# A change to a kernel

A Trainium2 kernel in raw Bass. Each change is traced through the code before it is run; then its result is given, and at the end why.

## The inputs

From the reference program:

~~~python
D_MODEL = 1024
BATCH = 1
SEQ = 1024
DEPTH = 1
DEC_BATCH = 8
DEC_SEQ = 1
PAST_LEN = 1024
PAGE_SIZE = 128
MIX_WIDTH = D_MODEL
FOX_HEADS = 8
FOX_HEAD_DIM = 64
FOX_WIDTH = FOX_HEADS * FOX_HEAD_DIM
GDN_HEADS = 4
GDN_HEAD_DIM = 128
GDN_WIDTH = GDN_HEADS * GDN_HEAD_DIM
GDN_CONV = 4
GDN_CHUNK = 64
FFN_DIM = 2816
FFN_CONV = 3
Q_BLOCK = 128
EPS = 1e-6
NEG_BIG = -1e30
FORGET_BIAS_INIT = 2.0
IN_SECTIONS = (FOX_WIDTH, FOX_WIDTH, FOX_WIDTH, FOX_HEADS,
               GDN_WIDTH, GDN_WIDTH, GDN_WIDTH, GDN_HEADS, GDN_HEADS, GDN_WIDTH)
IN_WIDTH = sum(IN_SECTIONS)
SPLIT_POINTS = tuple(sum(IN_SECTIONS[:i + 1]) for i in range(len(IN_SECTIONS) - 1))
GDN_QKV_SPLIT = (GDN_WIDTH, 2 * GDN_WIDTH)
kernel_name = 'fox_gdn_parallel_heads_convffn_step'
~~~

The reference program's inputs, by name, type and shape:

~~~text
x_prompt: float32 [1, 1024, 1024]
x_sample: float32 [8, 1, 1024]
cache_k: float32 [1, 80, 128, 8, 64]
cache_v: float32 [1, 80, 128, 8, 64]
cache_logf: float32 [1, 80, 128, 8]
state_gdn: float32 [1, 8, 4, 128, 128]
state_gdn_conv: float32 [1, 8, 3, 1536]
state_ffn_conv: float32 [1, 8, 2, 2816]
page_table: int32 [8, 8]
norm_mix: float32 [1, 1024]
w_in: float32 [1, 1024, 3600]
b_forget: float32 [1, 8]
gdn_a_log: float32 [1, 4]
gdn_dt_bias: float32 [1, 4]
w_gdn_conv: float32 [1, 4, 1536]
gdn_out_norm: float32 [1, 128]
w_out: float32 [1, 1024, 1024]
norm_ffn: float32 [1, 1024]
w_up: float32 [1, 1024, 5632]
w_ffn_conv: float32 [1, 3, 2816]
b_ffn_conv: float32 [1, 2816]
w_down: float32 [1, 2816, 1024]
norm_final: float32 [1024]
~~~

## The kernel

This version passes the check below. Parts that the changes do not touch are left out, as marked.

~~~python
from contextlib import ExitStack
import concourse.bass as bass
from concourse import mybir
ALU = mybir.AluOpType
ACT = mybir.ActivationFunctionType
AX = mybir.AxisListType
F32 = mybir.dt.float32
F32R = mybir.dt.float32r
I32 = mybir.dt.int32
RMAX = bass.bass_isa.ReduceOp.max
ds = bass.ds
P = 128
D = 1024
KC = D // P
SEQ = 1024
NBLK = SEQ // P
DEC = 8
# ... lines 18 to 20 left out
FH, FD = 8, 64
FW = FH * FD
GH, GD = 4, 128
GW = GH * GD
PAGES = 8
# ... lines 26 to 35 left out
SCALE = FD ** -0.5
LN_GSCALE = -0.5 * 4.852030263919617
EARLY_PAGES, POOL_PAGES = 28, 20
STEPS = 4
R_F, R_A, R_B, GROWS = 0, 32, 64, 96
# ... lines 41 to 49 left out
        self.sem = sem
        self.mixer_sem = mixer_sem
        self.sb = sb
        self.ps = ps
# ... lines 54 to 58 left out
        self.ones = ones
# ... lines 60 to 74 left out
        self.page_ids = page_ids
# ... lines 76 to 83 left out
def program(nc, t):
# ... lines 85 to 88 left out
    def mixer_sem(name):
        mixer_sems.append(nc.alloc_semaphore(name))
        return mixer_sems[-1]
# ... lines 92 to 95 left out
    def sb(name, shape, dt=F32, scope=None):
        return (scope or stack).enter_context(nc.sbuf_tensor(name, shape, dt))
    with stack:
        ps = stack.enter_context(nc.psum_tensor("ps", [P, 8, 512], F32))
# ... lines 100 to 104 left out
        ones = sb("ones", [P, P])
# ... lines 106 to 118 left out
        page_ids = sb("page_ids", [1, DEC * PAGES], I32)
# ... lines 120 to 125 left out
        with ExitStack() as act_scope:
            v.allocate_act("h1", act_scope)
            setup(nc, t, v, past_loaded)
            with ExitStack() as scope:
                tiles = Tiles(t, v, scope)
# ... lines 131 to 139 left out
    pe.matmul(out, w_hi, a_hi, start=first, stop=False)
    pe.matmul(out, w_hi, a_lo, start=False, stop=False)
    return pe.matmul(out, w_lo, a_hi, start=False, stop=last)
def load_pages(eng, v, t, loaded, first, end):
    with eng.Fori(first, end) as n:
        page = eng.value_load(v.page_ids[0:1, ds(n, 1)], min_val=0, max_val=t["cache_logf"].shape[1] - 1)
# ... lines 146 to 149 left out
        def sb(name, shape, dt=F32):
            return v.sb(name, shape, dt, scope)
# ... lines 152 to 161 left out
        ps = v.ps
# ... lines 163 to 169 left out
        S = norm_signals(v.mixer_sem, "n0")
# ... lines 171 to 341 left out
def gates(nc, t, v, past_loaded, tiles):
    with ExitStack() as scope:
        def sb(name, shape, dt=F32):
            return v.sb(name, shape, dt, scope)
        w_raw = sb("wg_raw", [P, KC, FH + 2 * GH])
        w_hi = sb("wg_hi", [P, KC, GROWS], F32R)
        w_lo = sb("wg_lo", [P, KC, GROWS], F32R)
# ... lines 349 to 353 left out
        ps = v.ps
        w_loaded, b_loaded = v.mixer_sem("wg_loaded"), v.mixer_sem("gbias_loaded")
        prepared, bias_set = v.mixer_sem("g_prepared"), v.mixer_sem("g_bias_zeroed")
        split_hi, split_lo = v.mixer_sem("wg_split_hi"), v.mixer_sem("wg_split_lo")
        summed, y_ready, mag_ready = v.mixer_sem("g_summed"), v.mixer_sem("g_y_ready"), v.mixer_sem("g_mag_ready")
        coef_ready, gate_ready, beta_ready = v.mixer_sem("g_coef_ready"), v.mixer_sem("g_gate_ready"), v.mixer_sem("g_beta_ready")
        run_ready, turned, sel_ready = v.mixer_sem("g_run_ready"), v.mixer_sem("g_turned"), v.mixer_sem("g_sel_ready")
        dec_done, gates_out, stored, eg_done, dec_copied = v.mixer_sem("g_dec_done"), v.mixer_sem("g_gates_out"), v.mixer_sem("g_stored"), v.mixer_sem("g_eg_done"), v.mixer_sem("g_dec_copied")
        w_view = t["w_in"][0].rearrange("(k p) n -> p k n", p=P)
# ... lines 363 to 365 left out
        def _(sp):
            sp.dma_start(w_raw[:, :, 0:FH], w_view[:, :, C_FF:C_FF + FH]).then_inc(w_loaded, 16)
            sp.dma_start(w_raw[:, :, FH:], w_view[:, :, C_GA:C_GA + 2 * GH]).then_inc(w_loaded, 16)
# ... lines 369 to 382 left out
        def _(pool):
# ... lines 384 to 396 left out
            pool.memset(w_lo[:].bitcast(F32), 0.0)
            pool.drain()
            pool.drain().then_inc(prepared, 1)
            for i in range(5):
                tiles.split_lo(pool, i)
# ... lines 402 to 416 stand in the diff
            act.activation(mag[:], mag[:], ACT.Exp, scale=-1.0)
            act.wait_ge(b_loaded, 48)
            act.activation(coef[R_A:R_A + 32, :], coef[R_A:R_A + 32, :], ACT.Exp).then_inc(coef_ready, 1)
# ... lines 420 to 424 left out
            act.activation(gate[R_B:R_B + 32, :], gate[R_B:R_B + 32, :], ACT.Exp).then_inc(beta_ready, 1)
            tiles.evacuate_fox(act, 0, 2)
            act.wait_ge(dec_copied, 1)
            act.activation(v.dec_gates[:, 0], v.dec_gates[:, 0], ACT.Exp).then_inc(eg_done, 1)
# ... lines 429 to 431 left out
        def _(pe):
            pe.wait_ge(split_lo, 1)
# ... lines 434 to 447 left out
            pe.matmul(ps[:, 2, 0:P], v.ones[0:GROWS, :], dsel[:], start=True, stop=True).then_inc(dec_done, 1)
# ... lines 449 to 459 left out
        def _(dve):
# ... lines 461 to 463 left out
            ins.then_inc(split_lo, 1)
# ... lines 465 to 483 left out
            for r, n in ((R_F, FH), (R_A, GH), (R_B, GH)):
# ... lines 485 to 489 left out
                else:
                    at = 64 if r == R_A else 96
# ... lines 492 to 516 left out
    def __init__(self, sem, per=0):
        self.sem, self.per = sem, per
def need(eng, c, j, n):
    value = j * c.per + n
    if value > 0:
        eng.wait_ge(c.sem, value)
# ... lines 523 to 525 left out
NTILES = 28
# ... lines 527 to 542 left out
        for k, (slot, pos) in enumerate(PIECE_PLACE):
# ... lines 544 to 547 left out
def ring_counts(pieces):
    at, r = {}, 0
# ... lines 550 to 554 left out
        for slot in range(-1, NBLK):
# ... lines 556 to 565 left out
    return at
# ... lines 567 to 569 left out
    return r % 2 if r < EARLY_PIECES else 5 + r % 2
# ... lines 571 to 582 stand in the diff
        self.piece_out = v.mixer_sem("m_piece_out")
# ... lines 584 to 598 stand in the diff
            pe.wait_ge(self.w_split_lo, n + 1)
        if r >= 2:
            pe.wait_ge(self.piece_out, r - 1)
        for k in range(KC):
            mm = split_piece(pe, v.ps[:, ring_bank(r), 0:GRP], self.w_hi[:, n % 2, k], self.w_lo[:, n % 2, k],
                             v.hi[:, k, g * GRP:(g + 1) * GRP], v.lo[:, k, g * GRP:(g + 1) * GRP],
                             k, k == 0, k == KC - 1)
        mm.then_inc(self.piece_done, 1)
# ... lines 607 to 614 stand in the diff
    def evacuate_fox(self, act, n, g):
        r = RING_AT["w", n, g]
        dst = {"v": self.vT, "k": self.kT, "q": self.qT}[kind_of(n)[0]]
        act.wait_ge(self.piece_done, r + 1)
        act.activation(dst[:, g * GRP:(g + 1) * GRP], self.v.ps[:, ring_bank(r), 0:GRP], ACT.Copy).then_inc(self.piece_out, 1)
# ... lines 620 to 626 left out
NROUND = len(ROUND_AT)
# ... lines 628 to 633 stand in the diff
            return v.sb(name, shape, dt, scope)
        ps = v.ps
        qT, kT, vT = tiles.qT, tiles.kT, tiles.vT
# ... lines 637 to 644 left out
        ck_row = sb("ck_row", [P, 2, SEQ])
# ... lines 646 to 652 stand in the diff
        kv_dec = sb("kv_dec", [DEC, 2, P])
# ... lines 654 to 670 stand in the diff
        dec_mix = sm(2 * DEC).rearrange("p (n b) -> p n b", n=2)
        conv_j = sm(3 * 28).rearrange("p (y n) -> p y n", y=3)
        def count(name, per):
            return Count(v.mixer_sem("m_" + name), per)
        piece_done, piece_out = tiles.piece_done, tiles.piece_out
        nat_turned, nat_out, nat_stored = count("nat_turned", 1), count("nat_out", 2), count("nat_stored", 64)
        dec_cols, self_done, kv_out = count("dec_cols", 1), count("self_done", 1), count("kv_out", 1)
        q_wide_done, q_wide_out = count("q_wide_done", 1), count("q_wide_out", 2)
        ck_loaded, diag_ready = count("ck_loaded", 16), count("diag_ready", NBLK)
        qk_done, scored = count("qk_done", 2 * NROUND), count("scored", 2 * NROUND)
        expd, p_turned = count("expd", 2 * NBLK), count("p_turned", 2 * NBLK)
        p_out_a, p_out_b = count("p_out_a", COPIES), count("p_out_b", COPIES)
# ... lines 683 to 694 stand in the diff
        tail_out, tail_stored = count("tail_out", 1), count("tail_stored", 32)
        y_stored = [count(f"gdn_stored{y}", 16) for y in range(4)]
        ext_zeroed = v.mixer_sem("m_ext_zeroed")
        ctx_copied = v.mixer_sem("m_ctx_copied")
        passed = {e: v.mixer_sem("m_passed_" + e) for e in ("dve", "pool", "sp")}
        def settle(eng, name):
            eng.sem_inc(passed[name], 1)
        NP_ = t["cache_k"].shape[1]
        def evacuated(eng, kind, j):
            eng.wait_ge(piece_out, RING_AT["w", tile_of(kind, j), NG - 1] + 1)
        block = scope.enter_context(nc.Block())
# ... lines 706 to 723 stand in the diff
                sp.dma_start(ck_row[:], v.gate_dram[R_F + 2 * j:R_F + 2 * j + 2, :].unsqueeze(0).broadcast_to([P, 2, SEQ])).then_inc(ck_loaded.sem, 16)
            def store_mix(j):
                need(sp, normed, j, 1)
                settle(sp, "sp")
                sp.dma_start(v.mix_dram[j][:, 0:SEQ], mix_out).then_inc(mix_stored.sem, 16)
            def store_dec(j):
                need(sp, dec_out, j, 1)
# ... lines 731 to 761 stand in the diff
        @block.tensor
        def _(pe):
            def project(j, slot, pos):
                for n, g in PIECES.get((j, slot, pos), ()):
                    tiles.project(pe, n, g)
            def l2_sums(j, y):
                need(pe, sq_ready, j, y + 1)
                for part in range(NG):
                    r, w = RING_AT["l2", j, y] + part, CONV // NG
                    pe.wait_ge(piece_out, r - 1)
                    pe.matmul(ps[:, ring_bank(r), 0:w], v.ones[:], sqr[:, part * w:(part + 1) * w], start=True, stop=True).then_inc(piece_done, 1)
# ... lines 773 to 787 left out
            def turn_probs(j, i, h):
                need(pe, expd, j, 2 * i + h + 1)
                at = copy_out_at(i, h)
# ... lines 791 to 801 left out
            def weigh_values(j, i):
# ... lines 803 to 805 left out
                if i == 0 and j:
                    need(pe, normed, j - 1, 1)
                need(pe, pv_out, j, i)
                for c in range(i + 1):
                    for h in range(2):
# ... lines 811 to 827 stand in the diff
                for c in range(NBLK):
# ... lines 829 to 832 left out
                mm.then_inc(nat_turned.sem, 1)
# ... lines 834 to 845 stand in the diff
                    need(pe, nat_out, j, 2)
                    evacuated(pe, "q", j)
                    scores(j, 0, 0)
                    for b in range(DEC):
                        mm = pe.matmul(ps[:, 2 + b // 4, (b % 4) * P:(b % 4 + 1) * P], qT[:, SEQ + b:SEQ + b + 1].broadcast_to([P, P]), v.ident[:], start=True, stop=True)
# ... lines 851 to 868 left out
            def slot(j, i):
# ... lines 870 to 883 left out
                    turn_tail(j)
# ... lines 885 to 896 stand in the diff
                kind, j = kind_of(n)
# ... lines 898 to 909 left out
                if y == 3:
                    act.activation(e[:, TAPS - 1 + a:TAPS - 1 + a + GRP], src, ACT.Copy).then_inc(piece_out, 1)
# ... lines 912 to 929 left out
            def rstd_out(j, y):
# ... lines 931 to 935 left out
                act.activation(sqr[:], sqr[:], ACT.Exp, scale=-0.5, bias=(LN_GSCALE, 0.0)[y]).then_inc(rs_ready.sem, 1)
            def store_tail(j):
# ... lines 938 to 940 left out
                act.activation(tail_rows[:].rearrange("p y n -> p (y n)"), ps[0:TAPS - 1 + DEC, ring_bank(r), 0:3 * P], ACT.Copy).then_inc(piece_out, 1)
# ... lines 942 to 953 left out
            def probs_out(j, i, h):
                n = min(4, i + 1)
                need(act, p_turned, j, 2 * i + h + 1)
                act.activation(probT[:, h, 0:n], ps[:, 2, 0:n * P].rearrange("p (c i) -> p c i", c=n), ACT.Copy).then_inc(p_out_a.sem, 1)
            def values_out(j, i):
# ... lines 959 to 961 left out
                act.activation(mix[:, i * P:(i + 1) * P], ps[:, 4, 0:P], ACT.Copy).then_inc(pv_out.sem, 1)
            def tap0(j, y):
# ... lines 964 to 972 left out
                act.activation(conv[:, y], ext[:, y % 2, 0:CONV], ACT.Copy, scale=conv_j[:, y, 0:1]).then_inc(tap_done.sem, 1)
            def square(j, y):
                need(act, l2_out, j, y)
                if y == 0:
                    need(act, r_wide, j, 0)
# ... lines 978 to 988 stand in the diff
                if j < STEPS:
                    need(act, nat_turned, j, 1)
                    act.activation(v_nat[:, 0:4], ps[:, 0].rearrange("p (c i) -> p c i", c=4), ACT.Copy)
                    need(act, y_stored[0], j, 0)
                    act.activation(k_nat[:, 0:4], ps[:, 2].rearrange("p (c i) -> p c i", c=4), ACT.Copy).then_inc(nat_out.sem, 1)
                    pieces_out(j, -1, "a")
                    need(act, q_wide_done, j, 1)
                    act.activation(q_wide[:, 0:4], ps[:, 2].rearrange("p (c i) -> p c i", c=4), ACT.Copy).then_inc(q_wide_out.sem, 1)
# ... lines 997 to 1010 left out
            def slot(j, i):
# ... lines 1012 to 1027 left out
                if i == 3:
                    tap0(j, 2)
                    for y in range(2):
                        need(act, conv_done, j, y + 1)
# ... lines 1032 to 1039 stand in the diff
                    store_tail(j)
                if i == 5:
# ... lines 1042 to 1047 left out
                    store(j, 2, conv[:, 2])
                    store(j, 3, z)
# ... lines 1050 to 1062 stand in the diff
        def _(pool):
            for s in range(2):
                ins = pool.memset(ext[:, s, 0:TAPS - 1], 0.0)
            ins.then_inc(ext_zeroed, 1)
            def make_diag(j, i):
# ... lines 1068 to 1070 left out
                if before >= 0:
                    bj, bi = divmod(before, NBLK)
# ... lines 1073 to 1111 stand in the diff
                r = ROUND_AT[i, p]
                rest = 512 if p < rounds_of(i) - 1 else i * P
# ... lines 1114 to 1138 left out
            def probs_out(j, i, h):
                need(dve, p_turned, j, 2 * i + h + 1)
                if i < 4:
                    a, n = 0, i + 1
                else:
# ... lines 1144 to 1198 stand in the diff
                    ins = dve.tensor_tensor(dec_mix[r, j % 2], d_tmp[r], d_den[r, :, h], ALU.mult)
                ins.then_inc(dec_out.sem, 1)
# ... lines 1201 to 1217 left out
            def l2_scale(j, y):
                need(dve, rs_ready, j, y + 1)
                dve.tensor_tensor(conv[:, y], conv[:, y], sqr[:], ALU.mult).then_inc(l2_out.sem, 1)
            def prologue(j):
# ... lines 1222 to 1224 left out
                if j < STEPS:
# ... lines 1226 to 1232 left out
                    dve.tensor_copy(v_dec[:, j % 2], vT[:, SEQ:TOK])
                    dve.tensor_tensor(qk_self, qT[:, SEQ:TOK], kT[:, SEQ:TOK], ALU.mult).then_inc(dec_cols.sem, 1)
                    need(dve, nat_turned, j, 1)
                    dve.tensor_copy(v_nat[:, 4:8], ps[:, 1].rearrange("p (c i) -> p c i", c=4))
# ... lines 1237 to 1243 stand in the diff
                if j < STEPS:
                    score_round(j, 0, 0)
                    need(dve, q_wide_done, j, 1)
                    dve.tensor_copy(q_wide[:, 4:8], ps[:, 3].rearrange("p (c i) -> p c i", c=4)).then_inc(q_wide_out.sem, 1)
# ... lines 1248 to 1254 stand in the diff
                for half, bank in enumerate((7, 4)):
                    cols = slice(512 * half, 512 * half + 512)
                    ins = dve.tensor_tensor(mix_out[:, cols], mix[:, cols], ps[:, bank], ALU.mult)
                ins.then_inc(normed.sem, 1)
            def slot(j, i):
# ... lines 1260 to 1264 left out
                probs_out(j, i, 1)
# ... lines 1266 to 1317 stand in the diff
    with ExitStack() as scope:
        def sb(name, shape, dt=F32):
            return v.sb(name, shape, dt, scope)
        ps = v.ps
# ... lines 1322 to 1333 left out
        small = [sb(f"g_small{s}", [P, 128]) for s in range(PAIR)]
# ... lines 1335 to 1349 left out
        kq_dot, kq_prod, delta, d_tmp = ([small[s][:, 88 + 8 * n:96 + 8 * n] for s in range(PAIR)] for n in range(4))
        def count(name, per):
            return [Count(v.mixer_sem(f"g_{name}{s}"), per) for s in range(PAIR)]
        def loads(name):
            return [Count(v.mixer_sem(f"g_{name}{h}")) for h in range(GH)]
        rows_loaded, k_loaded, v_loaded, q_loaded, s_loaded, z_loaded = (loads(n) for n in ("rows_loaded", "k_loaded", "v_loaded", "q_loaded", "s_loaded", "z_loaded"))
# ... lines 1356 to 1368 left out
        passed = v.mixer_sem("g_passed_pool")
# ... lines 1370 to 1373 left out
        def _(sp):
            def load_first(s, h):
                sp.dma_start(gc_row[h][:], v.gate_dram[R_A + h:R_A + h + 1, :].broadcast_to([P, SEQ])).then_inc(rows_loaded[h].sem, 16)
# ... lines 1377 to 1399 left out
        def _(pe):
# ... lines 1401 to 1415 left out
            def invert_levels(pair):
                for l in range(1, 7):
# ... lines 1418 to 1426 left out
                    for s, h in heads(pair):
                        for hf in range(2):
                            n = 2 * (l - 1) + hf
                            need(pe, z_out[s], pair, n + 1)
                            for c in range(4 * hf, 4 * hf + 4):
                                at = (c % 4) * P // 2
# ... lines 1433 to 1707 left out
def out_projection(nc, t, v, act_t, w, up, S):
    with ExitStack() as scope:
        ps = v.ps
# ... lines 1711 to 1714 left out
        w_raw, w_hi, w_lo = w
        mix_loaded = [v.sem(f"mix_loaded{k}") for k in range(KC)]
        w_loaded = [v.sem("wo_loaded0"), v.sem("wo_loaded1")]
        x_loaded, mix_hi, mix_lo = v.sem("x1_loaded"), v.sem("mix_hi"), v.sem("mix_lo")
        w_split_hi, w_split_lo = v.sem("wo_split_hi"), v.sem("wo_split_lo")
        piece_done, piece_out, x_saved = v.sem("wo_piece_done"), v.sem("wo_piece_out"), v.sem("x1_saved")
        w_view = t["w_out"][0].rearrange("(k p) n -> p k n", p=P)
# ... lines 1722 to 1818 left out
            up = {"loaded": [v.sem("wu_loaded0"), v.sem("wu_loaded1")], "hi": v.sem("wu_split_hi"), "lo": v.sem("wu_split_lo")}
# ... lines 1820 to 1824 left out
        S = norm_signals(v.sem, "n2")
        ffn_down(nc, t, v, act_t, xT, sq, S)
        finish(nc, t, v, act_t, xT, sq, S)
def ffn_up(nc, t, v, act_t, w, up, S):
    with ExitStack() as scope:
        def sb(name, shape, dt=F32):
            return v.sb(name, shape, dt, scope)
        ps = v.ps
        w_raw, w_hi, w_lo = w
        xT, normed, rstd = act_t[:, 0:KC], act_t[:, KC:2 * KC], act_t[:, 2 * KC + 2]
# ... lines 1835 to 1839 left out
        w_loaded, w_split_hi, w_split_lo = up["loaded"], up["hi"], up["lo"]
# ... lines 1841 to 1844 left out
        w_view = t["w_up"][0].rearrange("(k p) n -> p k n", p=P)
# ... lines 1846 to 1882 left out
        def _(act):
# ... lines 1884 to 1887 left out
            def split(f, i):
                act.wait_ge(w_loaded[i], f * 16 + 32)
                act.wait_ge(piece_done, f * (2 * NG) + NG * (i + 3))
                act.activation(w_hi[:, i], w_raw[:, i], ACT.Copy).then_inc(w_split_hi, 1)
# ... lines 1892 to 1946 left out
def ffn_down(nc, t, v, act_t, xT, sq, S):
    with ExitStack() as scope:
        def sb(name, shape, dt=F32):
            return v.sb(name, shape, dt, scope)
        ps = v.ps
        COLS = 2
        PASSES = KC // COLS
        w_raw = sb("wd_raw", [P, 2, COLS * P])
        w_hi = sb("wd_hi", [P, 2, COLS * P], F32R)
        w_lo = sb("wd_lo", [P, 2, COLS * P], F32R)
        w_loaded = [v.sem("wd_loaded0"), v.sem("wd_loaded1")]
        w_split_hi, w_split_lo, used = v.sem("wd_split_hi"), v.sem("wd_split_lo"), v.sem("wd_used")
# ... lines 1959 to 1974 left out
        def _(sp):
            with sp.Fori(0, PASSES) as c:
                def load(n, k, i, slot, first, last):
                    sp.wait_ge(w_split_lo, n + (1 - 2 + CREDIT))
                    sp.dma_start(w_raw[:, i], t["w_down"][0, ds(k * P, P), ds(c * (COLS * P), COLS * P)]).then_inc(w_loaded[i], 16)
                over_chunks(sp, c, load)
        @block.gpsimd
        def _(pool):
            pool.sem_inc(w_split_lo, CREDIT)
            pool.dma_start(xT[:], v.x_dram).then_inc(x_loaded, 16)
            with pool.Fori(0, PASSES) as c:
                def split(n, k, i, slot, first, last):
                    pool.wait_ge(w_split_hi, n + 1)
                    pool.tensor_tensor(w_lo[:, i], w_raw[:, i], w_hi[:, i].bitcast(F32), ALU.subtract).then_inc(w_split_lo, 1)
# ... lines 1989 to 1994 left out
                def split(n, k, i, slot, first, last):
                    act.wait_ge(used, n + (1 - 2 + CREDIT))
                    if slot < 2:
                        act.activation(v.hi[:, slot], act_t[:, ds(k, 1)].rearrange("p a n -> p (a n)"), ACT.Copy).then_inc(a_hi, 1)
                    act.wait_ge(w_loaded[i], c * (8 * FT) + (k - i) * 8 + 16)
                    act.activation(w_hi[:, i], w_raw[:, i], ACT.Copy).then_inc(w_split_hi, 1)
# ... lines 2001 to 2030 left out
                def split(n, k, i, slot, first, last):
                    if slot < 2:
                        dve.wait_ge(a_hi, c * (FT - KEPT) + (k + 1))
                        dve.tensor_tensor(v.lo[:, slot], act_t[:, ds(k, 1)].rearrange("p a n -> p (a n)"), v.hi[:, slot].bitcast(F32),
                                          ALU.subtract).then_inc(a_lo, 1)
# ... lines 2036 to 2048 left out
        ps = v.ps
# ... lines 2050 to 2126 left out
~~~

## The check

Each version is built for the chip and then run in the instruction-level simulator with its race detector on. The run must end, and the outputs must be finite and agree with the reference within bounds. A version can fail by a data race, a semaphore race, a deadlock, NaN or inf, wrong values, a read of memory that it has not written, or a refusal by the build. The simulator fills memory that was never written with NaN and refuses most reads of bytes that still belong to an earlier tile. The race detector takes semaphore waits and drains, with what follows from them, as order. Queue order serves between TensorE's matmuls and transposes, except in the row-tile case below; on another engine it does not order a compute instruction's write after an earlier compute instruction's read, whatever the distance. It also counts as data races, when nothing orders them, two engines on one PSUM bank and 32-partition quadrant, reads included; two matmuls from different row tiles of one tiling mode into one bank and quadrant; and two Pool instructions in which different Q7 cores both read or both write the same 16 partitions, the cores being counted from each operand's start partition. A wait on an engine's compute instruction covers its earlier compute instructions. Most reads of SBUF or PSUM bytes last written under another tensor's name are refused, padding included.

## Change 1, to the kernel above

~~~diff
--- before.py
+++ after.py
@@ -402,15 +402,15 @@
         cols = [(0, FH, R_F), (FH, GH, R_A), (FH + GH, GH, R_B)]
         @block.scalar
         def _(act):
-            for i in range(2):
-                tiles.load(act, i)
+            tiles.load(act, 0)
             act.wait_ge(w_loaded, 32)
             act.wait_ge(prepared, 1)
             for a, n, r in cols:
                 ins = act.activation(w_hi[:, :, r:r + n], w_raw[:, :, a:a + n], ACT.Copy)
             ins.then_inc(split_hi, 1)
-            for i in range(2):
-                tiles.split(act, i)
+            tiles.split(act, 0)
+            tiles.load(act, 1)
+            tiles.split(act, 1)
             act.wait_ge(y_ready, 1)
             act.activation(mag[:], y[:], ACT.Abs)
             act.drain()
@@ -571,12 +571,12 @@
 class Tiles:
     def __init__(self, t, v, scope):
         self.v = v
-        self.w_raw = v.sb("wm_raw", [P, 2, KC, P], F32, scope)
+        self.w_raw = v.sb("wm_raw", [P, KC, P], F32, scope)
         self.w_hi = v.sb("wm_hi", [P, 2, KC, P], F32R, scope)
         self.w_lo = v.sb("wm_lo", [P, 2, KC, P], F32R, scope)
         self.qT, self.kT, self.vT = (v.sb(n, [P, TOK], F32, scope) for n in ("qT", "kT", "vT"))
         self.w_view = t["w_in"][0].rearrange("(k p) n -> p k n", p=P)
-        self.w_loaded = [v.mixer_sem("m_w_loaded0"), v.mixer_sem("m_w_loaded1")]
+        self.w_loaded = v.mixer_sem("m_w_loaded")
         self.w_split_hi = v.mixer_sem("m_w_split_hi")
         self.w_split_lo = v.mixer_sem("m_w_split_lo")
         self.piece_done = v.mixer_sem("m_piece_done")
@@ -584,15 +584,17 @@
     def load(self, act, n):
         kind, j = kind_of(n)
         col = (FOX_COL.get(kind) or GDN_COL.get(kind) or 0) + j * P
-        act.dma_start(self.w_raw[:, n % 2], self.w_view[:, :, col:col + P]).then_inc(self.w_loaded[n % 2], 16)
+        if n:
+            act.wait_ge(self.w_split_lo, n)
+        act.dma_start(self.w_raw[:], self.w_view[:, :, col:col + P]).then_inc(self.w_loaded, 16)
     def split(self, act, n):
-        act.wait_ge(self.w_loaded[n % 2], 16 * (n // 2 + 1))
+        act.wait_ge(self.w_loaded, 16 * (n + 1))
         if n >= 2:
             act.wait_ge(self.piece_done, RING_AT["w", n - 2, NG - 1] + 1)
-        act.activation(self.w_hi[:, n % 2], self.w_raw[:, n % 2], ACT.Copy).then_inc(self.w_split_hi, 1)
+        act.activation(self.w_hi[:, n % 2], self.w_raw[:], ACT.Copy).then_inc(self.w_split_hi, 1)
     def split_lo(self, pool, n):
         pool.wait_ge(self.w_split_hi, n + 1)
-        pool.tensor_tensor(self.w_lo[:, n % 2], self.w_raw[:, n % 2], self.w_hi[:, n % 2].bitcast(F32), ALU.subtract).then_inc(self.w_split_lo, 1)
+        pool.tensor_tensor(self.w_lo[:, n % 2], self.w_raw[:], self.w_hi[:, n % 2].bitcast(F32), ALU.subtract).then_inc(self.w_split_lo, 1)
     def project(self, pe, n, g):
         v, r = self.v, RING_AT["w", n, g]
         if g == 0:
@@ -607,8 +609,7 @@
     def refill(self, act, n, g):
         if n + 2 >= NTILES:
             return
-        if g == 0:
-            act.wait_ge(self.w_split_lo, n + 1)
+        if g == 1:
             self.load(act, n + 2)
         if g == NG - 1:
             self.split(act, n + 2)
@@ -628,6 +629,8 @@
 def copy_out_at(i, h):
     return i if i < 4 else 4 + 2 * (i - 4) + h
 COPIES = 12
+PAST = STEPS * DEC
+VALUES_AFTER = 4
 def fox(nc, t, v, tiles):
     with ExitStack() as scope:
         def sb(name, shape, dt=F32):
@@ -646,7 +649,7 @@
         diag = sb("ck_diag", [P, 2, 2, P])
         prob = sb("prob", [P, 2, 2, SEQ])
         probT = sb("probT", [P, 2, NBLK, P])
-        v_past = sb("v_past", [P, 2, PAGES, P])
+        v_past = sb("v_past", [P, 3, PAGES, P])
         k_past = sb("k_past", [P, 2, PAGES, P])
         mix = sb("mix", [P, SEQ])
         mix_out = conv[:, 2, 0:SEQ]
@@ -654,17 +657,18 @@
         tail = sb("conv_tail", [P, 3, TAPS - 1 + DEC])
         tail_rows = sb("conv_tail_rows", [TAPS - 1 + DEC, 3, P])
         rdiag = blocks(sqr[0:2 * NBLK, 0:SEQ])
-        small = sb("fox_small", [P, 780])
+        small = sb("fox_small", [P, 812])
         off = [0]
         def sm(n):
             off[0] += n
-            assert off[0] <= 780
+            assert off[0] <= 812
             return small[:, off[0] - n:off[0]]
         neg_max, row_sum, row_inv, part0, part1 = (sm(16) for _ in range(5))
         bias_j = sm(2 * DEC * PAGES).rearrange("p (b g h) -> p b g h", b=DEC, g=PAGES)
         score = sm(2 * DEC * PAGES).rearrange("p (b g h) -> p b g h", b=DEC, g=PAGES)
         dden = sm(2 * DEC * PAGES)
-        d_max, d_all, d_self, d_pself, d_den = (sm(2 * DEC).rearrange("p (b h) -> p b h", b=DEC) for _ in range(5))
+        d_max, d_all, d_den = (sm(2 * DEC).rearrange("p (b h) -> p b h", b=DEC) for _ in range(3))
+        d_self, d_pself = (sm(4 * DEC).rearrange("p (n b h) -> p n b h", n=2, b=DEC) for _ in range(2))
         qk_self, dnum, d_tmp = sm(DEC), sm(DEC), sm(DEC)
         q_dec, k_dec = sm(DEC), sm(DEC)
         v_dec = sm(2 * DEC).rearrange("p (n b) -> p n b", n=2)
@@ -683,12 +687,10 @@
         pv_done, pv_out = count("pv_done", NBLK), count("pv_out", NBLK)
         rinv_ready, r_turned, rdiag_ready = count("rinv_ready", 1), count("r_turned", 1), count("rdiag_ready", 1)
         r_wide, normed, mix_stored = count("r_wide", 1), count("normed", 1), count("mix_stored", 16)
-        k_loaded = [count("kpast_loaded0", 128 * 4), count("kpast_loaded1", 128 * 4)]
-        v_loaded = [count("vpast_loaded0", 128 * 4), count("vpast_loaded1", 128 * 4)]
-        k_used = count("kpast_used", DEC)
-        dmax_ready, dmax_all, dsub_ready, dexp = count("dmax_ready", 2), count("dmax_all", 2), count("dsub_ready", 2), count("dexp", 2)
-        v_weighed, v_summed = count("v_weighed", 4), count("v_summed", 4)
-        dval_done, dval_out = count("dval_done", 4), count("dval_out", 4)
+        k_loaded = [count(f"kpast_loaded{i}", 0) for i in range(2)]
+        v_loaded = [count(f"vpast_loaded{i}", 0) for i in range(3)]
+        k_used, dmax_ready, dmax_all, dsub_ready, dexp = (count(n, DEC) for n in ("kpast_used", "dmax_ready", "dmax_all", "dsub_ready", "dexp"))
+        v_weighed, v_summed, dval_done, dval_out = (count(n, DEC) for n in ("v_weighed", "v_summed", "dval_done", "dval_out"))
         dec_out, dec_stored = count("dec_out", 1), count("dec_stored", 16)
         ctx_in, tap_done, conv_done, conv_silu = count("ctx_in", 3), count("tap_done", 3), count("conv_done", 3), count("conv_silu", 2)
         sq_ready, rs_ready, l2_out = count("sq_ready", 2), count("rs_ready", 2), count("l2_out", 2)
@@ -706,18 +708,21 @@
         @block.sync
         def _(sp):
             sp.dma_start(t["new_gdn_conv_sample"][0, :, 0:2, :], t["state_gdn_conv"][0, :, 1:3, :]).then_inc(ctx_copied, 16)
-            def load_pages_of(j, dst, cache, b, loaded):
+            def pages_of(n):
                 settle(sp, "sp")
-                for g in range(PAGES):
-                    page = sp.value_load(v.page_ids[0:1, b * PAGES + g:b * PAGES + g + 1], min_val=0, max_val=NP_ - 1)
-                    sp.dma_start(dst[:, b % 2, g], cache[0, ds(page, 1)].rearrange("a p h d -> p (a h d)")[:, j * P:(j + 1) * P]).then_inc(loaded[b % 2].sem, 16)
-            def load_k(j, b):
-                need(sp, k_used, j, b - 1)
-                load_pages_of(j, k_past, t["cache_k"], b, k_loaded)
-            def load_v(j, q):
-                need(sp, dval_done, j, q)
-                for b in (2 * q, 2 * q + 1):
-                    load_pages_of(j, v_past, t["cache_v"], b, v_loaded)
+                b = n % DEC
+                return [sp.value_load(v.page_ids[0:1, b * PAGES + g:b * PAGES + g + 1], min_val=0, max_val=NP_ - 1)
+                        for g in range(PAGES)]
+            def load_past(n, dst, cache, pages, loaded):
+                j = n // DEC
+                for g, page in enumerate(pages):
+                    sp.dma_start(dst[:, g], cache[0, ds(page, 1)].rearrange("a p h d -> p (a h d)")[:, j * P:(j + 1) * P]).then_inc(loaded.sem, 16)
+            def load_k(n, pages):
+                load_past(n, k_past[:, n % 2], t["cache_k"], pages, k_loaded[n % 2])
+            def load_v(n, pages):
+                need(sp, dval_done, 0, n - 2)
+                settle(sp, "sp")
+                load_past(n, v_past[:, n % 3], t["cache_v"], pages, v_loaded[n % 3])
             def load_ck(j):
                 need(sp, scored, j, 0)
                 settle(sp, "sp")
@@ -731,31 +736,21 @@
                 settle(sp, "sp")
                 sp.dma_start(v.mix_dram[j][:, SEQ:TOK], dec_mix[:, j % 2]).then_inc(dec_stored.sem, 16)
             load_ck(0)
-            load_k(0, 0)
-            load_k(0, 1)
-            for j in range(STEPS + 1):
-                for slot in range(-1, NBLK):
-                    if j < STEPS:
-                        if slot in (0, 2, 4, 5):
-                            for b in {0: (2, 3), 2: (4,), 4: (5, 6), 5: (7,)}[slot]:
-                                load_k(j, b)
-                        if slot == 4:
-                            load_v(j, 0)
-                        if slot == 6:
-                            load_v(j, 1)
-                        if slot == 7 and j + 1 < STEPS:
-                            load_ck(j + 1)
-                            load_k(j + 1, 0)
-                            load_k(j + 1, 1)
-                    if j > 0:
-                        if slot == 0:
-                            load_v(j - 1, 2)
-                        if slot == 1:
-                            store_mix(j - 1)
-                        if slot == 2:
-                            load_v(j - 1, 3)
-                        if slot == 4:
-                            store_dec(j - 1)
+            held = {}
+            for n in range(PAST + DEC):
+                j, b = divmod(n, DEC)
+                if n < PAST:
+                    need(sp, k_used, 0, n - 1)
+                    held[n] = pages_of(n)
+                    load_k(n, held[n])
+                if b == 0 and 0 < j < STEPS:
+                    load_ck(j)
+                if b == 2 and j:
+                    store_mix(j - 1)
+                if b == 6 and j:
+                    store_dec(j - 1)
+                if 2 <= n < PAST + 2:
+                    load_v(n - 2, held.pop(n - 2))
             sp.wait_ge(ctx_copied, 16)
             sp.wait_ge(mix_stored.sem, 16 * STEPS)
             sp.wait_ge(dec_stored.sem, 16 * STEPS)
@@ -811,17 +806,14 @@
                         d = slice(h * FD, (h + 1) * FD)
                         mm = pe.matmul(ps[d, 4, 0:P], v_nat[:, c, d], probT[:, h, c], start=(c == 0), stop=(c == i))
                 mm.then_inc(pv_done.sem, 1)
-            def past_values(j, q):
-                need(pe, v_summed, j, q + 1)
-                need(pe, dval_out, j, q)
-                if q == 2:
-                    need(pe, normed, j, 1)
-                if q == 0:
-                    need(pe, kv_out, j, 1)
-                pe.matmul(ps[:, 7, 0:32], v.ones[:], score[:, 2 * q:2 * q + 2].rearrange("p b g h -> p (b g h)"), start=True, stop=True)
-                for b in range(2):
-                    mm = pe.matmul(ps[:, 7, 32 + b:33 + b], v_past[:, b, 0], v.ones[:, 0:1], start=True, stop=True)
-                mm.then_inc(dval_done.sem, 1)
+            def past_values(n):
+                need(pe, v_summed, 0, n + 1)
+                need(pe, dval_out, 0, n - 1)
+                if n % DEC == DEC // 2:
+                    need(pe, normed, n // DEC, 1)
+                at = 32 * (n % 2)
+                pe.matmul(ps[:, 7, at:at + 16], v.ones[:], score[:, n % DEC].rearrange("p g h -> p (g h)"), start=True, stop=True)
+                pe.matmul(ps[:, 7, at + 16:at + 17], v_past[:, n % 3, 0], v.ones[:, 0:1], start=True, stop=True).then_inc(dval_done.sem, 1)
             def turn_kv(j):
                 evacuated(pe, "v", j)
                 need(pe, scored, j, 0)
@@ -834,12 +826,11 @@
             def prologue(j):
                 if j:
                     weigh_values(j - 1, NBLK - 1)
-                    past_values(j - 1, 1)
                 if j < STEPS:
                     turn_kv(j)
                 if j:
                     need(pe, rinv_ready, j - 1, 1)
-                    need(pe, dval_out, j - 1, 2)
+                    need(pe, dval_out, j - 1, DEC // 2)
                     pe.transpose(ps[0:2 * NBLK, 7, 0:P], row_inv, v.ident[:]).then_inc(r_turned.sem, 1)
                 if j < STEPS:
                     project(j, -1, "a")
@@ -885,12 +876,13 @@
             for j in range(STEPS + 1):
                 prologue(j)
                 for i in range(NBLK):
-                    if j and i in (2, 4):
-                        past_values(j - 1, i // 2 + 1)
+                    n = NBLK * j + i - VALUES_AFTER
+                    if i and 0 <= n < PAST:
+                        past_values(n)
                     if j < STEPS:
                         slot(j, i)
-                        if i == 6:
-                            past_values(j, 0)
+                    if i == 0 and n >= 0:
+                        past_values(n)
         @block.scalar
         def _(act):
             def evacuate_gdn(n, g):
@@ -978,11 +970,11 @@
                 act.activation(sqr[:], conv[:, y], ACT.Square).then_inc(sq_ready.sem, 1)
             def store(j, y, src):
                 act.dma_start(v.gdn_dram[j, y][:, 0:src.shape[-1]], src).then_inc(y_stored[y].sem, 16)
-            def exp_decode(j, half):
-                r = slice(4 * half, 4 * half + 4)
-                need(act, dsub_ready, j, half + 1)
-                act.activation(score[:, r], score[:, r], ACT.Exp)
-                act.activation(d_pself[:, r], d_self[:, r], ACT.Exp).then_inc(dexp.sem, 1)
+            def exp_decode(n):
+                j, b = divmod(n, DEC)
+                need(act, dsub_ready, 0, n + 1)
+                act.activation(score[:, b], score[:, b], ACT.Exp)
+                act.activation(d_pself[:, j % 2, b], d_self[:, j % 2, b], ACT.Exp).then_inc(dexp.sem, 1)
             def prologue(j):
                 if j:
                     values_out(j - 1, NBLK - 1)
@@ -1032,8 +1024,6 @@
                         act.activation(conv[:, y], conv[:, y], ACT.Silu)
                     act.drain()
                     square(j, 0)
-                if i == 4:
-                    exp_decode(j, 0)
                 if i in L2_SLOT:
                     rstd_out(j, L2_SLOT.index(i))
                 if i == TAIL_SLOT:
@@ -1050,13 +1040,14 @@
                 if i == 6:
                     need(act, l2_out, j, 1)
                     store(j, 0, conv[:, 0])
-                if i == 7:
-                    exp_decode(j, 1)
             for j in range(STEPS + 1):
                 prologue(j)
-                if j < STEPS:
-                    for i in range(NBLK):
+                for i in range(NBLK):
+                    if j < STEPS:
                         slot(j, i)
+                    n = NBLK * j + i - 1
+                    if 0 <= n < PAST:
+                        exp_decode(n)
             for c in (*y_stored, nat_stored, tail_stored):
                 need(act, c, STEPS, 0)
         @block.gpsimd
@@ -1073,39 +1064,32 @@
                     need(pool, scored, bj, 2 * ROUND_AT[bi, rounds_of(bi) - 1] + 2)
                 pool.tensor_tensor(diag[:, i % 2], ck_row[:, :, i * P:(i + 1) * P], v.causal[:].unsqueeze(1).broadcast_to([P, 2, P]),
                                    ALU.add).then_inc(diag_ready.sem, 1)
-            def weigh(j, q):
-                need(pool, dexp, j, q // 2 + 1)
-                for b in (2 * q, 2 * q + 1):
-                    need(pool, v_loaded[b % 2], j, 128 * (b // 2 + 1))
-                    vb = v_past[:, b % 2].rearrange("p g (h d) -> p (g h) d", h=2)
-                    probs = score[:, b].rearrange("p g h -> p (g h)")
-                    ins = pool.tensor_tensor(vb, vb, probs.unsqueeze(2).broadcast_to([P, 2 * PAGES, FD]), ALU.mult)
-                ins.then_inc(v_weighed.sem, 1)
-            def all_max(j, half):
-                r = slice(4 * half, 4 * half + 4)
-                need(pool, dmax_ready, j, half + 1)
+            def weigh(n):
+                need(pool, dexp, 0, n + 1)
+                need(pool, v_loaded[n % 3], 0, 128 * (n // 3 + 1))
+                vb = v_past[:, n % 3].rearrange("p g (h d) -> p (g h) d", h=2)
+                probs = score[:, n % DEC].rearrange("p g h -> p (g h)")
+                pool.tensor_tensor(vb, vb, probs.unsqueeze(2).broadcast_to([P, 2 * PAGES, FD]), ALU.mult).then_inc(v_weighed.sem, 1)
+            def all_max(n):
+                b = n % DEC
+                need(pool, dmax_ready, 0, n + 1)
                 settle(pool, "pool")
-                pool.partition_all_reduce(d_all[:, r].rearrange("p b h -> p (b h)"), d_max[:, r].rearrange("p b h -> p (b h)"), P, RMAX).then_inc(dmax_all.sem, 1)
+                pool.partition_all_reduce(d_all[:, b], d_max[:, b], P, RMAX).then_inc(dmax_all.sem, 1)
             SPLIT_AT = {0: 5, 1: 6, 3: 7, 4: 8, 5: 9, 6: 10, 7: 11}
             for j in range(STEPS + 1):
                 if j < STEPS:
                     make_diag(j, 0)
                     make_diag(j, 1)
                 for i in range(NBLK):
+                    n = NBLK * j + i
+                    if 0 <= n - 1 < PAST:
+                        all_max(n - 1)
                     if j < STEPS and i + 2 < NBLK:
                         make_diag(j, i + 2)
-                    if j and i in (0, 2):
-                        weigh(j - 1, 2 + i // 2)
-                    if j < STEPS:
-                        if i == 3:
-                            all_max(j, 0)
-                        if i == 4:
-                            weigh(j, 0)
-                        if i == 6:
-                            all_max(j, 1)
-                            weigh(j, 1)
-                        if i in SPLIT_AT and SPLIT_AT[i] + 7 * j < NTILES:
-                            tiles.split_lo(pool, SPLIT_AT[i] + 7 * j)
+                    if j < STEPS and i in SPLIT_AT and SPLIT_AT[i] + 7 * j < NTILES:
+                        tiles.split_lo(pool, SPLIT_AT[i] + 7 * j)
+                    if 0 <= n - 2 < PAST:
+                        weigh(n - 2)
         @block.vector
         def _(dve):
             def score_round(j, i, p):
@@ -1144,55 +1128,51 @@
                     a, n = 4, i - 3
                 dve.tensor_copy(probT[:, h, a:a + n], ps[:, 3, 0:n * P].rearrange("p (c i) -> p c i", c=n)).then_inc(p_out_b.sem, 1)
             def dec_score(j, b):
+                n = DEC * j + b
                 need(dve, q_wide_out, j, 2)
-                need(dve, k_loaded[b % 2], j, 128 * (b // 2 + 1))
-                if b >= 4 and j:
-                    need(dve, v_weighed, j - 1, 4)
-                    need(dve, dval_done, j - 1, 4)
-                elif b < 4 and j:
-                    need(dve, dval_done, j - 1, 2)
-                k = k_past[:, b % 2]
+                need(dve, k_loaded[n % 2], 0, 128 * (n // 2 + 1))
+                need(dve, dval_done, 0, n - DEC + 1)
+                k = k_past[:, n % 2]
                 dve.tensor_tensor(k, k, q_wide[:, b:b + 1].broadcast_to([P, PAGES, P]), ALU.mult)
                 dve.drain()
                 dve.tensor_reduce(score[:, b].rearrange("p g h -> p (g h)"), k.rearrange("p g (h d) -> p (g h) d", h=2), AX.X, ALU.add).then_inc(k_used.sem, 1)
-            def dec_max(j, half):
-                r = slice(4 * half, 4 * half + 4)
                 dve.drain()
-                s = score[:, r].rearrange("p b g h -> p (b g) h")
-                dve.scalar_tensor_tensor(out=s, in0=s, scalar=SCALE, in1=bias_j[:, r].rearrange("p b g h -> p (b g) h"), op0=ALU.mult, op1=ALU.add)
+                dve.scalar_tensor_tensor(out=score[:, b], in0=score[:, b], scalar=SCALE, in1=bias_j[:, b], op0=ALU.mult, op1=ALU.add)
                 dve.drain()
-                dve.tensor_reduce(d_max[:, r], score[:, r].rearrange("p b g h -> p b h g"), AX.X, ALU.max).then_inc(dmax_ready.sem, 1)
-            def dec_less_max(j, half):
-                r = slice(4 * half, 4 * half + 4)
-                need(dve, dmax_all, j, half + 1)
-                dve.tensor_tensor(d_max[:, r], d_all[:, r], d_self[:, r], ALU.max)
+                dve.tensor_reduce(d_max[:, b], score[:, b].rearrange("p g h -> p h g"), AX.X, ALU.max).then_inc(dmax_ready.sem, 1)
+            def dec_less_max(n):
+                j, b = divmod(n, DEC)
+                need(dve, dmax_all, 0, n + 1)
+                dve.tensor_tensor(d_max[:, b], d_all[:, b], d_self[:, j % 2, b], ALU.max)
                 dve.drain()
-                dve.tensor_tensor(score[:, r], score[:, r], d_max[:, r].unsqueeze(2).broadcast_to([P, 4, PAGES, 2]), ALU.subtract)
-                dve.tensor_tensor(d_self[:, r], d_self[:, r], d_max[:, r], ALU.subtract).then_inc(dsub_ready.sem, 1)
-            def sum_pages(j, q):
-                need(dve, v_weighed, j, q + 1)
-                for n in (4, 2, 1):
-                    ins = dve.tensor_tensor(v_past[:, :, 0:n], v_past[:, :, 0:n], v_past[:, :, n:2 * n], ALU.add)
-                    if n > 1:
+                dve.tensor_tensor(score[:, b], score[:, b], d_max[:, b].unsqueeze(1).broadcast_to([P, PAGES, 2]), ALU.subtract)
+                dve.tensor_tensor(d_self[:, j % 2, b], d_self[:, j % 2, b], d_max[:, b], ALU.subtract).then_inc(dsub_ready.sem, 1)
+            def sum_pages(n):
+                need(dve, v_weighed, 0, n + 1)
+                vb = v_past[:, n % 3]
+                for m in (4, 2, 1):
+                    ins = dve.tensor_tensor(vb[:, 0:m], vb[:, 0:m], vb[:, m:2 * m], ALU.add)
+                    if m > 1:
                         dve.drain()
                 ins.then_inc(v_summed.sem, 1)
-            def past_out(j, q):
-                need(dve, dval_done, j, q + 1)
-                dve.tensor_copy(dden[:, 32 * q:32 * q + 32], ps[:, 7, 0:32])
-                dve.tensor_copy(dnum[:, 2 * q:2 * q + 2], ps[:, 7, 32:34]).then_inc(dval_out.sem, 1)
+            def past_out(n):
+                need(dve, dval_done, 0, n + 1)
+                b, at = n % DEC, 32 * (n % 2)
+                dve.tensor_copy(dden[:, 16 * b:16 * b + 16], ps[:, 7, at:at + 16])
+                dve.tensor_copy(dnum[:, b:b + 1], ps[:, 7, at + 16:at + 17]).then_inc(dval_out.sem, 1)
             def dec_result(j):
-                need(dve, dexp, j, 2)
+                need(dve, dexp, j, DEC)
                 dve.drain()
                 dve.tensor_reduce(d_den, dden.rearrange("p (b g h) -> p b h g", b=DEC, g=PAGES), AX.X, ALU.add)
                 dve.drain()
-                dve.tensor_tensor(d_den, d_den, d_pself, ALU.add)
+                dve.tensor_tensor(d_den, d_den, d_pself[:, j % 2], ALU.add)
                 dve.drain()
                 dve.reciprocal(d_den, d_den)
                 need(dve, dec_stored, j, -16)
                 for h in range(2):
                     r = slice(h * FD, (h + 1) * FD)
                     dve.drain()
-                    dve.tensor_tensor(d_tmp[r], v_dec[r, j % 2], d_pself[r, :, h], ALU.mult)
+                    dve.tensor_tensor(d_tmp[r], v_dec[r, j % 2], d_pself[r, j % 2, :, h], ALU.mult)
                     dve.drain()
                     dve.tensor_tensor(d_tmp[r], d_tmp[r], dnum[r], ALU.add)
                     dve.drain()
@@ -1237,7 +1217,6 @@
                     need(dve, y_stored[0], j, 0)
                     dve.tensor_copy(k_nat[:, 4:8], ps[:, 3].rearrange("p (c i) -> p c i", c=4)).then_inc(nat_out.sem, 1)
                 if j:
-                    past_out(j - 1, 1)
                     need(dve, r_turned, j - 1, 1)
                     dve.tensor_tensor(rdiag, ps[0:2 * NBLK, 7, 0:P].unsqueeze(1).broadcast_to([2 * NBLK, NBLK, P]),
                                       v.row_of[:].unsqueeze(2).broadcast_to([2 * NBLK, NBLK, P]), ALU.mult).then_inc(rdiag_ready.sem, 1)
@@ -1248,7 +1227,7 @@
                     need(dve, self_done, j, 1)
                     need(dve, nat_stored, j, 0)
                     dve.tensor_copy(kv_dec[:].rearrange("p n d -> p (n d)"), ps[0:DEC, 7, 0:2 * P])
-                    dve.tensor_scalar(d_self, ps[:, 7, 2 * P:2 * P + 2 * DEC].rearrange("p (h b) -> p b h", h=2), SCALE, None, ALU.mult).then_inc(kv_out.sem, 1)
+                    dve.tensor_scalar(d_self[:, j % 2], ps[:, 7, 2 * P:2 * P + 2 * DEC].rearrange("p (h b) -> p b h", h=2), SCALE, None, ALU.mult).then_inc(kv_out.sem, 1)
             def normalise(j):
                 need(dve, r_wide, j, 1)
                 need(dve, y_stored[2], j, 16)
@@ -1266,52 +1245,37 @@
             for j in range(STEPS + 1):
                 prologue(j)
                 for i in range(NBLK):
-                    if j and i in (2, 4):
-                        past_out(j - 1, i // 2 + 1)
+                    n = NBLK * j + i
                     if j < STEPS:
                         slot(j, i)
-                    if j:
-                        if i == 0:
-                            normalise(j - 1)
-                        if i == 1:
-                            sum_pages(j - 1, 2)
-                        if i == 3:
-                            sum_pages(j - 1, 3)
-                        if i == 4:
-                            dec_result(j - 1)
+                    if 0 <= n - 1 < PAST:
+                        dec_less_max(n - 1)
+                    if j and i == 0:
+                        normalise(j - 1)
+                    if 0 <= n - 3 < PAST:
+                        sum_pages(n - 3)
+                    if i == 4 and j:
+                        dec_result(j - 1)
+                    if 0 <= n - VALUES_AFTER < PAST:
+                        past_out(n - VALUES_AFTER)
                     if j == STEPS:
                         continue
+                    dec_score(j, i)
                     if i == 0:
                         context(j, 0)
-                        dec_score(j, 0)
-                        dec_score(j, 1)
                     if i == 1:
                         context(j, 1)
                         taps(j, 0)
                     if i == 2:
                         taps(j, 1)
-                        dec_score(j, 2)
                     if i == 3:
                         context(j, 2)
-                        dec_score(j, 3)
-                        dec_max(j, 0)
                     if i == 4:
-                        dec_less_max(j, 0)
                         taps(j, 2)
-                        dec_score(j, 4)
                     if i == 5:
                         l2_scale(j, 0)
-                        sum_pages(j, 0)
-                        dec_score(j, 5)
-                    if i == 6:
-                        dec_score(j, 6)
-                        dec_score(j, 7)
-                        dec_max(j, 1)
                     if i == 7:
-                        past_out(j, 0)
-                        dec_less_max(j, 1)
                         l2_scale(j, 1)
-                        sum_pages(j, 1)
 PAIR = 2
 PAIRS = GH // PAIR
 def gdn(nc, t, v):
~~~

### Trace

1. Hunks in order.
- gates: act order becomes load 0, split 0, load 1, split 1.
- Tiles: `wm_raw` goes from two slots to one, `w_loaded` becomes one semaphore, `load` waits on `w_split_lo`, and `refill` loads at g == 1.
- fox buffers: constants PAST = 32 and VALUES_AFTER = 4; `v_past` has 3 slots; `fox_small` is 812 wide; `d_self` and `d_pself` are doubled.
- Counts: the decode semaphores now count per batch row.
- SP: one loop over n loads k, v, ck and stores.
- PE: `past_values(n)` writes bank 7 at columns 0 or 32; the prologue's past_values goes and its dval_out wait becomes DEC//2.
- ACT: `exp_decode(n)` runs per row.
- Pool: `weigh(n)` and `all_max(n)` run per row.
- DVE: `dec_score`, `dec_less_max`, `sum_pages`, `past_out` and `dec_result` are re-timed.

2. Single `w_raw`. Does a load overwrite data still being read? `load(n)` waits `w_split_lo` >= n, so split_lo(n-1) has ended. That Pool instruction itself waited `w_split_hi` >= n, the act split. Both readers are covered. In gates, load 1 needs split_lo(0), which Pool issues after its own preparation and after split 0 on act; no cycle there. `w_loaded` reaches 16(n+1), and only one load is in flight. Closed for data.

3. Refill timing. `refill(n, 1)` now waits for split_lo(n+1). Pool issues tiles 5 to 11 at slots 0, 1, 3, 4, 5, 6, 7. Whether act reaches refill(n, 1) before the DVE work that Pool's slot needs depends on PIECE_PLACE, which is left out. No printed line shows a cycle.

4. Small space. Old sum: 80 + 128*3 + 16*5 + 24 + 16 + 16 + 16 + 84 = 700. New d_max, d_all, d_den take 48 and the doubled pair 64, giving 112 against 80: growth 32, and 780 + 32 = 812. Closed. `v_past` grows 4 KiB per partition while `w_raw` falls 4 KiB.

5. SP and k_past. Load_k(n) waits k_used >= n-1, so dec_score(n-2), the last user of slot n % 2, is done. For n = 0 and 1 there is no wait. `k_loaded[n % 2]` needs 128(n//2 + 1), which is 8 pages times 16 per row. Row n+2's load starts only after row n was consumed, so increments of two rows never mix. Closed.

6. SP and v_past. Load_v(n) waits dval_done >= n-2, so past_values(n-3), the last reader of slot n % 3, is done. Those matmuls waited for v_summed, hence for weigh and sum_pages. At SP iteration n, load_v(n-2) needs past_values(n-5), at PE slot n-1, which does not need k of row n+1. Last load: n = 33 loads row 31. Closed.

7. The score row. dec_score(n) waits dval_done >= n-7, which is past_values(n-8), reader of the same score row. For n = 8 that is row 0, done at PE slot 4. Weigh and exp of that row precede it. `d_self[:, j % 2]` for step j is written in the prologue of j; dec_less_max(8j-1) in slot 0 still uses the other half. Pool's all_max(n) is fed by dmax_ready n+1 and answered by dmax_all n+1. Closed.

8. Bank 7 around the prologue. PE waits dval_out >= 8(j-1)+4 before the transpose of `row_inv` into bank 7. past_out(8j-5) is the DVE's slot 7 call of step j-1, so the earlier reads are finished. The removed `need(pe, kv_out, j, 1)`: for j = 0, past_values(0) waits v_summed >= 1, given at DVE slot 3, after the prologue's kv_out instruction. For j >= 1, row b == 4 waits normed(j-1), issued after that prologue. A wait on an engine's compute instruction covers its earlier compute instructions, so both close.

9. Bank 7 between consecutive rows. PE:
`need(pe, v_summed, 0, n + 1)`
`need(pe, dval_out, 0, n - 1)`
then matmuls into `ps[:, 7, at:at + 16]` and column at + 16, at = 32*(n % 2). DVE's `past_out(n)` reads the same bank, then increments `dval_out`, so after past_out(k) the value is k+1. The wait n-1 therefore proves only past_out(n-2). Is past_out(n-1), which reads the other 32 columns, ordered before past_values(n)?

10. Take n = 1. dval_out threshold is 0, so `need` emits no wait. v_summed >= 2 comes from sum_pages(1). In the DVE loop at iteration m the order is slot, dec_less_max(m-1), sum_pages(m-3), then past_out(m-4). At m = 4: sum_pages(1), then past_out(0). The v_summed increment thus precedes past_out(0) and does not cover it. PE runs past_values(1) at the head of its slot 5, while past_out(0) is two or so instructions later on DVE. The middle trip n = 12 is different: b == 4 waits normed, issued at DVE slot 0 of step 2, after past_out(11) in slot 7, so it closes. n = 13 does not: threshold 12 is past_out(11), v_summed 14 is at m = 16, and past_out(12) follows it at m = 16. The last, n = 31: threshold 30 is past_out(29), v_summed 32 at m = 34, past_out(30) later at m = 34.

11. Could another wait cover it? PE's own slot m waits for DVE's score and probability copies, which the loop puts in `slot(j, i)`, before sum_pages. In step 4 (n = 29 to 31) no attention slots run at all: PE at i = 7 of step 4 issues past_values(31) with only the two quoted waits. DVE at m = 34 still has past_out(30) after sum_pages(31). Nothing orders the read of bank 7, columns 0 to 16, against the matmul writing columns 32 to 48.

12. Do different columns excuse it? The Trainium skill's PSUM page says that a TensorE write and a VectorE read in one bank and 32-partition quadrant collide even at disjoint columns. Both cover all 128 partitions of bank 7, so all four quadrants clash.

13. Forecast weighing. The bank 7 pair past_out(n-1) against past_values(n) is unordered for most rows, first at n = 1, and the tail of step 4 shows it without any left-out line. The refill wait is a lesser, unseen deadlock risk. The arithmetic looks right otherwise, so the first failure expected is a PSUM bank race.

Verdict before the run: it fails with a data race (chance of passing: 6 in 100).

### Result

The version failed with a data race.

~~~text
PsumBankConflict: PSUM bank conflict (core 0): PE WRITE(ps) and the earlier DVE READ(ps) both use PSUM bank 7, partitions 0-31, and nothing orders them: the earlier instruction is DVE instruction #196 and engine PE is only synchronized with DVE instructions through #194.
Prior Instruction I-10165 : DVE TensorCopy out=[dt.float32@fox_small_set+584:[[812, 128], [1, 1]]] in=[dt.float32@ps_set+3600:[[4096, 128], [1, 1]]]  update:S[m_dval_out]++1
Current Instruction I-5875 :  PE Matmult wait:S[m_v_summed]>=2 out=[dt.float32@ps_set+3616:[[4096, 128], [1, 16]]] in=[dt.float32@fox_small_set+224:[[812, 128], [1, 16]], dt.float32@ones_set:[[128, 128], [1, 128]]] start_tensor_calc=True stop_tensor_calc=True tile_size=(128, 128) tile_position=(0, 0) 
~~~

## Trying a fix

Steps 9 and 10 found it: `ps` offsets 3600 and 3616 are bank 7 columns 16 and 32, `past_out(0)`'s second copy against `past_values(1)`. DVE #196 lies beyond #194, which `m_v_summed` >= 2 covers. The `dval_out` threshold must be n.

~~~diff
--- before.py
+++ after.py
@@ -809,5 +809,5 @@
             def past_values(n):
                 need(pe, v_summed, 0, n + 1)
-                need(pe, dval_out, 0, n - 1)
+                need(pe, dval_out, 0, n)
                 if n % DEC == DEC // 2:
                     need(pe, normed, n // DEC, 1)
~~~

With threshold n, `past_values(n)` follows both copies of `past_out(n - 1)`, for every row and across steps. No cycle appears: that copy needs only `past_values(n - 1)` and stands after `sum_pages(n)` in the same DVE iteration, which PE awaits already; `dec_result` between them waits on earlier work. Space is unchanged. What remains is the refill order, which rests on the left-out `PIECE_PLACE`, and a later fault the early stop may have hidden. A pass is the likelier outcome. Chance of passing: 78 in 100.

The patched version passed the check.

The run confirms that threshold n removes the race, and no later failure was behind it; it was not run on a chip. The patch cures the fault but gives up overlapping `past_values(n)` with `past_out(n - 1)`, so alternating columns 0 and 32 no longer serves a purpose. "must be n" is too strong: issuing `dec_result` and then `past_out(n - 1)` ahead of `sum_pages(n)` would let `v_summed` cover the read.

## Why change 1 failed

The deciding unit is the bank and the 32-partition quadrant, in the check's rule and in the PSUM page that step 12 names. Before the change, `need(pe, dval_out, j, q)` made each group wait for the preceding copy.

A chip is at risk too. The same page says that such an overlap raises `PSUM_COLLISION` and that colliding reads mostly return wrong data; whether the two overlap in time there is not shown.

The trace in hindsight. Steps 9, 10 and 12 decided it, and they hold, except that `past_out` reads only 17 of what step 9 calls "the other 32 columns".

Step 11 is false in "PE at i = 7 of step 4 issues past_values(31)". With n = 8*4 + i - 4, row 31 falls at i = 3, while i = 7 gives 35, outside PAST. Its conclusion about the tail stands.

Step 3 rested on the left-out `PIECE_PLACE`. The patched version keeps the same `refill` and ran to its end, so that deadlock doubt is settled in the simulator.

To carry over. When a PSUM handoff is relaxed from one outstanding result to two by alternating columns, check whether both halves lie in one bank and quadrant. If they do, the write must still be ordered after the other engine's last read there, for example by a wait on that read or on a later compute instruction of the same engine; a semaphore incremented by an instruction issued before that read does not cover it.
